# A change to a kernel

A Trainium2 kernel in raw Bass. Each change is traced through the code before it is run; then its result is given, and at the end why.

## The inputs

From the reference program:

~~~python
D_MODEL = 1024
BATCH = 1
SEQ = 256
DEPTH = 2
GRID_W = 64
CTX_LEN = 256
N_HEADS = 8
N_KV_HEADS = 2
HEAD_DIM = 64
GROUP = N_HEADS // N_KV_HEADS
ATTN_W = N_HEADS * HEAD_DIM
KV_W = N_KV_HEADS * HEAD_DIM
CONV_W = D_MODEL // 2
CONV_K = 3
WINDOW = 128
BLOCK = 128
D_FF = 2816
ROPE_THETA = 10000.0
EPS = 1e-6
N_MOD = 9
NEG_INF = -1e30
PROJ_SIZES = (ATTN_W, KV_W, KV_W, CONV_W, CONV_W, CONV_W, D_MODEL, D_MODEL)
PROJ_W = ATTN_W + 2 * KV_W + 3 * CONV_W + 2 * D_MODEL
kernel_name = 'hybrid_dit_gqa_sink_shortconv_macaron'
_drawn_inputs = setup_inputs
def setup_inputs(seed: int = 0) -> dict:
    key = jax.random.key(seed)
    ks = jax.random.split(key, 20)
    def nrm(k, shape, scale):
        return jax.random.normal(k, shape, jnp.float32) * scale
    return {
        'x': nrm(ks[0], (BATCH, SEQ, D_MODEL), 1.0),
        'c': nrm(ks[1], (BATCH, D_MODEL), 1.0),
        'ctx': nrm(ks[2], (BATCH, CTX_LEN, D_MODEL), 1.0),
        'c_ctx': nrm(ks[3], (D_MODEL,), 1.0),
        'w_ada': nrm(ks[4], (DEPTH, D_MODEL, N_MOD * D_MODEL), 0.5 * D_MODEL ** -0.5),
        'b_ada': nrm(ks[5], (DEPTH, N_MOD * D_MODEL), 0.02),
        'norm_w': 1.0 + nrm(ks[6], (DEPTH, 3, D_MODEL), 0.02),
        'ffn1_wi': nrm(ks[7], (DEPTH, D_MODEL, 2 * D_FF), D_MODEL ** -0.5),
        'ffn1_wo': nrm(ks[8], (DEPTH, D_FF, D_MODEL), D_FF ** -0.5),
        'w_in': nrm(ks[9], (DEPTH, D_MODEL, PROJ_W), D_MODEL ** -0.5),
        'conv_w': nrm(ks[10], (DEPTH, CONV_K, CONV_W), CONV_K ** -0.5),
        'sink': nrm(ks[11], (DEPTH, N_HEADS), 0.5),
        'w_oa': nrm(ks[12], (DEPTH, ATTN_W, D_MODEL), ATTN_W ** -0.5),
        'w_ob': nrm(ks[13], (DEPTH, CONV_W, D_MODEL), CONV_W ** -0.5),
        'w_out': nrm(ks[14], (DEPTH, D_MODEL, D_MODEL), D_MODEL ** -0.5),
        'ffn2_wi': nrm(ks[15], (DEPTH, D_MODEL, 2 * D_FF), D_MODEL ** -0.5),
        'ffn2_wo': nrm(ks[16], (DEPTH, D_FF, D_MODEL), D_FF ** -0.5),
        'final_norm_w': 1.0 + nrm(ks[17], (D_MODEL,), 0.02),
    }
def setup_inputs(seed=0):
    import zlib
    import numpy as np
    out = dict(_drawn_inputs(seed))
    spreads = {}
    factors = {'ctx': 3.357, 'norm_w': 4.582, 'sink': 8.0, 'final_norm_w': 2.88}
    for name, (base, spread) in spreads.items():
        noise = np.random.default_rng([zlib.crc32(name.encode()), seed]).standard_normal(out[name].shape)
        drawn = base * np.exp(spread * noise) if base else spread * noise
        out[name] = __import__('jax').numpy.asarray(drawn.astype(out[name].dtype))
    for name, factor in factors.items():
        out[name] = (out[name] * factor).astype(out[name].dtype)
    return out
~~~

## The kernel

This version passes the check below. Parts that the changes do not touch are left out, as marked.

~~~python
from contextlib import ExitStack
import numpy as np
import concourse.bass as bass
from concourse import mybir
P = 128
F32 = mybir.dt.float32
F32R = mybir.dt.float32r
ALU = mybir.AluOpType
ACT = mybir.ActivationFunctionType
AX_X = mybir.AxisListType.X
D = 1024
DC = D // P
SEQ = 256
CTX = 256
TOK = SEQ + CTX
DEPTH = 2
NMOD = 9
HEADS, KV_HEADS, HD = 8, 2, 64
# ... lines 19 to 23 left out
DFF = 2816
FC = DFF // P
GROUPS = FC // 2
# ... lines 27 to 36 left out
RING = 4
PIECE = 8 * P
V_NORM, V_CONV, V_FIN, V_C = 0, 48, 72, 80
V_BADA = 96
NVEC = V_BADA + DEPTH * NMOD * DC
def shape_constants():
# ... lines 43 to 54 left out
    return np.concatenate([np.cos(ang), np.sin(ang), rot, np.eye(P), np.full((P, P), 1.0 / D),
                           np.where(k <= q, 0.0, NEG), np.where(k >= q, 0.0, NEG)], axis=1).astype(np.float32)
N_CONST = 2 * SEQ + 5 * P
WI_P, WO_P, OA_P, OB_P, OUT_P = 4 * GROUPS, FC, CC, CC, DC
UNITS = ["kv", "q0", "q1", "c0", "u0", "b0", "c1", "u1", "b1"] + [f"g{i}" for i in range(8)]
PROJ_P = 2 * len(UNITS)
ACT_UNITS = [u for u, k in enumerate(UNITS) if k[0] in "qkcg"]
DVE_UNITS = [u for u, k in enumerate(UNITS) if k[0] in "ub"]
def piece_plan():
    first, n, ways = {}, 0, []
    for l in range(DEPTH):
        for name, count in (("wi1", WI_P), ("wo1", WO_P), ("proj", PROJ_P), ("oa", OA_P), ("ob", OB_P),
                            ("out", OUT_P), ("wi2", WI_P), ("wo2", WO_P)):
            first[name, l] = n
            ways += [4 if name == "proj" and 2 <= j < 6 else 2 if name == "oa" else 1 for j in range(count)]
            n += count
    at, loaded = [0] * RING, []
    for j, w in enumerate(ways):
        at[j % RING] += 16 * w
# ... lines 74 to 80 stand in the diff
    return (m + 4) % 8
def build(nc, x, c, ctx, c_ctx, w_ada, b_ada, norm_w, ffn1_wi, ffn1_wo, w_in, conv_w, sink, w_oa, w_ob, w_out,
          ffn2_wi, ffn2_wo, final_norm_w, consts, out):
    stack = ExitStack()
    with stack:
        def sb(name, shape, dt=F32):
            return stack.enter_context(nc.sbuf_tensor(name, shape, dt))
        def sem(name):
            return stack.enter_context(nc.semaphore(name))
        X = sb("X", [P, DC, TOK])
        hH = sb("hH", [P, DC, TOK], F32R)
        with ExitStack() as s:
            adaC = s.enter_context(nc.sbuf_tensor("adaC", [P, 4, D], F32))
        hL = sb("hL", [P, DC, TOK], F32R)
        raw = sb("raw", [P, RING, PIECE])
        wH = sb("wH", [P, RING, PIECE], F32R)
        wL = sb("wL", [P, RING, PIECE], F32R)
        T = sb("T", [P, 4, TOK])
        cst = sb("cst", [P, N_CONST])
        VT = sb("VT", [P, NVEC])
        mod = sb("mod", [P, DEPTH * NMOD, DC, 2])
        normA = sb("normA", [P, 3 * DEPTH, DC, 2])
        gateH = sb("gateH", [P, 3 * DEPTH, DC, 2])
        cact = sb("cact", [P, 2, DC])
        sinkP = sb("sinkP", [P, DEPTH * HEADS])
        sinkN = sb("sinkN", [P, DEPTH * HEADS])
# ... lines 107 to 109 left out
        with ExitStack() as r:
            adaA = r.enter_context(nc.sbuf_tensor("adaA", [P, 2, D], F32))
            with ExitStack() as s:
                GH = s.enter_context(nc.sbuf_tensor("GH", [P, FC, TOK], F32R))
                GL = s.enter_context(nc.sbuf_tensor("GL", [P, FC, TOK], F32R))
            with ExitStack() as s:
                s.enter_context(nc.sbuf_tensor("hidden_front", [P, FC - 4, TOK], F32))
                rowS = s.enter_context(nc.sbuf_tensor("rowS", [P, TOK], F32))
                s.enter_context(nc.sbuf_tensor("hidden_mid", [P, 3 + FC - 4, TOK], F32))
                adaB = s.enter_context(nc.sbuf_tensor("adaB", [P, 2, D], F32))
            with ExitStack() as s:
                s.enter_context(nc.sbuf_tensor("before_squares", [P, 36, TOK], F32))
                sqT = s.enter_context(nc.sbuf_tensor("sqT", [P, 4, TOK], F32))
            with ExitStack() as s:
                def mb(name, shape, dt=F32):
                    return s.enter_context(nc.sbuf_tensor(name, shape, dt))
                QH = mb("QH", [P, 4, TOK], F32R)
                QL = mb("QL", [P, 4, TOK], F32R)
                KH = mb("KH", [P, TOK], F32R)
                KL = mb("KL", [P, TOK], F32R)
                V32 = mb("V32", [P, TOK])
                VH = mb("VH", [P, 4, P], F32R)
                VL = mb("VL", [P, 4, P], F32R)
                YH = mb("YH", [P, CC, TOK], F32R)
                YL = mb("YL", [P, CC, TOK], F32R)
                GA = mb("GA", [P, DC, TOK])
                PTH = mb("PTH", [P, 3, TOK], F32R)
                PTL = mb("PTL", [P, 3, TOK], F32R)
                with ExitStack() as s2:
                    GB = s2.enter_context(nc.sbuf_tensor("GB", [P, DC, TOK], F32))
                cC = mb("cC", [P, 2, TOK])
                cU = mb("cU", [P, 2, 2, SEQ + 2])
                cY = mb("cY", [P, 2, TOK])
                ropeT = mb("ropeT", [P, 2, SEQ])
            with ExitStack() as s:
                xin = s.enter_context(nc.sbuf_tensor("xin", [P, 4, D], F32))
                vin = s.enter_context(nc.sbuf_tensor("vin", [P, 3, P], F32))
                ada0a = s.enter_context(nc.sbuf_tensor("ada0a", [P, 4, D], F32))
                s.enter_context(nc.sbuf_tensor("around_rows", [P, 9, P], F32))
                ada0b = s.enter_context(nc.sbuf_tensor("ada0b", [P, 8, D], F32))
            with ExitStack() as s:
                yout = s.enter_context(nc.sbuf_tensor("yout", [P, 2, D], F32))
        ps = [stack.enter_context(nc.psum_tensor(f"ps{i}", [P, TOK], F32)) for i in range(8)]
        cosT, sinT = cst[:, 0:SEQ], cst[:, SEQ:2 * SEQ]
        o = 2 * SEQ
        ada0 = [ada0a[:, k] for k in range(4)] + [ada0b[:, k] for k in range(8)] + [adaC[:, k] for k in range(4)]
        ada = [adaA[:, 0], adaA[:, 1], adaB[:, 0], adaB[:, 1]]
        rotM, ident, meanM, mask0, mask1 = (cst[:, o + j * P:o + (j + 1) * P] for j in range(5))
        loaded = [sem(f"loaded{i}") for i in range(RING)]
        hi_done = sem("hi_done")
        lo_done = sem("lo_done")
        w_used = sem("w_used")
        in_vec, in_x, in_c, in_sink = sem("in_vec"), sem("in_x"), sem("in_c"), sem("in_sink")
        ada0_loaded = [sem(f"ada0_loaded{i}") for i in range(4)]
        ada_loaded = [sem(f"ada_loaded{i}") for i in range(4)]
        ada_used = sem("ada_used")
# ... lines 166 to 169 left out
        ada_out = sem("ada_out")
        vec_T, vec_out, c_silu = sem("vec_T"), sem("vec_out"), sem("c_silu")
        x_T = sem("x_T")
# ... lines 173 to 180 left out
        h_hi, h_lo = sem("h_hi"), sem("h_lo")
# ... lines 182 to 211 left out
        def wait_chunk(eng, l, name, m):
# ... lines 213 to 215 left out
            else:
                pieces = {"wo1": WO_P, "oa": OA_P, "ob": OB_P, "out": OUT_P, "wo2": WO_P}[name]
                eng.wait_ge(w_used, FIRST[name, l] + pieces)
        squares = [T[:, m] for m in range(4)] + [sqT[:, m] for m in range(4)]
        SUM_TILES = (0, 1, 2, 4, 6)
        block = stack.enter_context(nc.Block())
        @block.sync
        def _(sp):
            sp.dma_start(vin[0:48, 0, :], norm_w.rearrange("l j (k p) -> (l j k) p", p=P)).then_inc(in_vec, 16)
            sp.dma_start(vin[V_CONV:72, 0, :], conv_w.rearrange("l j (k p) -> (l j k) p", p=P)).then_inc(in_vec, 16)
            sp.dma_start(vin[V_FIN:80, 0, :], final_norm_w.rearrange("(k p) -> k p", p=P)).then_inc(in_vec, 16)
            sp.dma_start(vin[V_C:88, 0, :], c.rearrange("b (k p) -> (b k) p", p=P)).then_inc(in_vec, 16)
            sp.dma_start(vin[88:96, 0, :], c_ctx.rearrange("(k p) -> k p", p=P)).then_inc(in_vec, 16)
# ... lines 229 to 242 stand in the diff
                else:
                    sp.wait_ge(lo_done, i * 4 + (n0 + j - RING + 1))
            def load_columns(n0, j, src, kh, col, i=0):
                slot_free(n0, j, i)
                s = (n0 + j) % RING
                sp.dma_start(raw[:, s, :].rearrange("p (k n) -> p k n", k=4),
                             src.rearrange("(k p) n -> p k n", p=P)[:, 4 * kh:4 * kh + 4, bass.ds(col, 2 * P)]
                             ).then_inc(loaded[s], 16)
            def load_rows(n0, j, src, k, i=0):
                slot_free(n0, j, i)
                s = (n0 + j) % RING
# ... lines 254 to 265 stand in the diff
                        load_rows(n0, j, wo, i * RING + j, i)
                for j in range(FC // RING * RING, FC):
                    load_rows(n0, j, wo, j)
            for l in range(DEPTH):
                ffn_loads(l, "1", ffn1_wi[l], ffn1_wo[l])
                n0 = FIRST["proj", l]
                wv = w_in[l].rearrange("(k p) n -> p k n", p=P)
                for u, kind in enumerate(UNITS[:9]):
                    i = int(kind[1]) if kind != "kv" else 0
                    for kh in range(2):
                        if kind[0] == "q":
                            n = n0 + 2 * u + kh
                            slot_free(n, 0)
                            dst = raw[:, n % RING, :].rearrange("p (k b r d) -> p k b r d", k=4, b=2, r=2)
                            for b in range(2):
                                for r in range(2):
                                    col = Q0 + (2 * i + b + 4 * r) * HD
                                    sp.dma_start(dst[:, :, b, r, :], wv[:, 4 * kh:4 * kh + 4, col:col + HD]
                                                 ).then_inc(loaded[n % RING], 16)
                        else:
                            col = {"k": K0, "b": B0, "c": C0, "u": U0}[kind[0]] + 2 * P * i
                            load_columns(n0 + 2 * u + kh, 0, w_in[l], kh, col)
                with sp.Fori(0, 4) as i:
                    for j in range(4):
                        load_columns(n0 + 18, j, w_in[l], j % 2, i * (4 * P) + (j // 2) * 2 * P + GA0, i)
                for b in range(4):
                    n = FIRST["oa", l] + b
                    slot_free(n, 0)
                    for r in range(2):
                        sp.dma_start(raw[r * HD:(r + 1) * HD, n % RING, :],
                                     w_oa[l, (b + 4 * r) * HD:(b + 4 * r + 1) * HD, :]).then_inc(loaded[n % RING], 16)
# ... lines 297 to 301 left out
            for tb in range(2):
                sp.wait_ge(fin_out, 2 * tb + 2)
                sp.dma_start(out[0, tb * P:(tb + 1) * P, :], yout[:, tb, :]).then_inc(stored, 16)
            sp.wait_ge(stored, 32)
        @block.gpsimd
        def _(pool):
            def load_ada(mi, k, base, i=None):
                l, j = mi
                need = 4 * base + k // 2 - 1
                if i is None:
                    wait(pool, ada_used, need)
                    src = w_ada[l, k * P:(k + 1) * P, j * D:(j + 1) * D]
                else:
# ... lines 315 to 321 stand in the diff
                load_ada((0, 2), k, 2)
            with pool.Fori(1, 7) as i:
                for k in range(DC):
                    load_ada((0, 2), k, 2, i)
            pool.wait_ge(m_lo, 8)
            with pool.Fori(0, NMOD) as i:
# ... lines 328 to 330 left out
        def _(pe):
            mm = nc.tensor.matmul
            def triple(dst, wa, wb, ra, rb, start, stop, group_check=True):
                kw = {} if group_check else {"skip_group_check": True}
                mm(dst, wa, ra, start=start, stop=False, **kw)
# ... lines 336 to 344 stand in the diff
                if p == 0:
                    if i is None:
                        wait(pe, row_out, base)
# ... lines 348 to 354 stand in the diff
                                  start=(p == 0), stop=(p == 3), skip_group_check=True)
                last.then_inc(ada_used, 1)
            def ada_turn(base, i=None):
                pe.wait_ge(row_out, base + 1 if i is None else i + (base + 1))
                if i is None:
                    wait(pe, ada_out, base)
                else:
                    pe.wait_ge(ada_out, i + base)
                for q in range(4):
                    last = nc.tensor.transpose(ps[6][:, q * P:(q + 1) * P], rowS[:, q * P:(q + 1) * P], ident)
                last.then_inc(ada_T, 1)
            def columns_piece(n0, j, banks, kh, t, i=0, v=None):
                s = (n0 + j) % RING
                pe.wait_ge(lo_done, i * 4 + (n0 + j + 1))
                for k in range(4):
                    kk = 4 * kh + k
                    ws = [slice(k * 2 * P + b * P, k * 2 * P + (b + 1) * P) for b in range(2)]
                    if v is not None:
                        pe.wait_ge(h_hi, h_count(v, kk))
                        for b, w in enumerate(ws):
                            mm(ps[banks + b][:, 0:t], wH[:, s, w], hH[:, kk, 0:t], start=(kk == 0), stop=False,
                               skip_group_check=True)
                            mm(ps[banks + b][:, 0:t], wL[:, s, w], hH[:, kk, 0:t], start=False, stop=False,
                               skip_group_check=True)
                        pe.wait_ge(h_lo, h_count(v, kk))
                        for b, w in enumerate(ws):
                            last = mm(ps[banks + b][:, 0:t], wH[:, s, w], hL[:, kk, 0:t], start=False,
                                      stop=(kk == DC - 1), skip_group_check=True)
                        continue
                    for b, w in enumerate(ws):
                        last = triple(ps[banks + b][:, 0:t], wH[:, s, w], wL[:, s, w], hH[:, kk, 0:t], hL[:, kk, 0:t],
                                      kk == 0, kk == DC - 1, False)
                last.then_inc(w_used, 1)
            def rows_piece(n0, j, k, ra, rb, t, start, stop, i=0, bank_wait=None):
                s = (n0 + j) % RING
                pe.wait_ge(lo_done, i * 4 + (n0 + j + 1))
                for m in range(DC):
                    if bank_wait is not None:
                        bank_wait(m)
                    last = triple(ps[bank_of(m)][:, 0:t], wH[:, s, m * P:(m + 1) * P], wL[:, s, m * P:(m + 1) * P],
                                  ra[:, bass.ds(k, 1), 0:t].rearrange("p a t -> p (a t)") if not isinstance(k, int) else ra[:, k, 0:t],
                                  rb[:, bass.ds(k, 1), 0:t].rearrange("p a t -> p (a t)") if not isinstance(k, int) else rb[:, k, 0:t],
# ... lines 397 to 399 left out
                last.then_inc(w_used, 1)
            def mean_squares(v):
                t = T_NORM[v]
                wait(pe, x_ready, x_count(v, 0))
                for i, m in enumerate(SUM_TILES):
# ... lines 405 to 416 left out
            def norm_pe(v):
                mean_squares(v)
                spread_roots(v)
            def ffn(f, v):
                l, name = f // 2, "12"[f % 2]
# ... lines 422 to 456 stand in the diff
                    pe.wait_ge(ada_out, ada0 + count)
                def bank_wait(m):
                    if m == 4:
                        pe.wait_ge(a_out, 2 * GROUPS * (f + 1))
                    if m == 6:
                        pe.wait_ge(g_silu, 2 * GROUPS * (f + 1))
                pe.wait_ge(g_lo, 2 * GROUPS * (f + 1) - 2)
                for j in range(RING):
                    rows_piece(n0, j, j, GH, GL, t, j == 0, False, bank_wait=bank_wait if j == 0 else None)
                with pe.Fori(1, FC // RING) as i:
                    for j in range(RING):
                        rows_piece(n0, j, i * RING + j, GH, GL, t, False, False, i)
                pe.wait_ge(g_lo, 2 * GROUPS * (f + 1))
                for j in range(FC // RING * RING, FC):
# ... lines 471 to 484 left out
            def scores(l, s):
# ... lines 486 to 490 left out
                for j in range(tiles(l)):
                    if s > 0:
                        pe.wait_ge(pt_lo, tile_count(l, s - 1, j))
                    for q in range(2 if j == 2 else 1):
# ... lines 495 to 497 left out
                        dst = ps[4 + j][:, 0:TOK] if j < 2 else ps[6][:, q * CTX:(q + 1) * CTX]
                        last = triple(dst, QH[rows, b, qs], QL[rows, b, qs], KH[rows, keys], KL[rows, keys], True, True)
                    last.then_inc(s_mm, 1)
            def transpose_probs(l, s):
                for j in range(tiles(l)):
                    pe.wait_ge(p_norm, tile_count(l, s, j))
                    for q in range(4):
                        src = T[:, j, q * P:(q + 1) * P] if j < 2 else \
# ... lines 506 to 508 left out
            def weigh_values(l, s):
# ... lines 510 to 512 left out
                for kb in range(4):
                    ks = slice(kb * P, (kb + 1) * P)
                    last = triple(ps[7][:, 0:SEQ].rearrange("p (t q) -> p t q", t=2), VH[:, kb, :], VL[:, kb, :],
                                  PTH[:, 0:2, ks], PTL[:, 0:2, ks], kb == 0, kb == 3)
                if l == 0:
                    for kb in range(2):
                        ks = slice(kb * CTX, (kb + 1) * CTX)
# ... lines 520 to 574 left out
            for m in range(DC):
                if m >= 4:
                    pe.wait_ge(x_ready, m - 3)
                for tb in range(4):
                    last = nc.tensor.transpose(ps[m % 4][:, tb * P:(tb + 1) * P], xin[:, tb, m * P:(m + 1) * P], ident)
                last.then_inc(x_T, 1)
            mean_squares(0)
            spread_roots(0)
# ... lines 583 to 592 stand in the diff
                mixers(l)
                norm_pe(3 * l + 2)
                ffn(2 * l + 1, 3 * l + 2)
                norm_pe(3 * l + 3)
            for m in range(DC):
# ... lines 598 to 602 left out
        def _(act):
            av = nc.scalar.activation
            def hi(n0, j=0, i=0):
                s = (n0 + j) % RING
                if n0 + j >= PIECES and isinstance(i, int):
                    return
                if isinstance(i, int):
                    act.wait_ge(loaded[s], LOADED[n0 + j + 4 * i])
                    wait(act, w_used, n0 + j + 4 * i - RING + 1)
                else:
                    act.wait_ge(loaded[s], i * 16 + LOADED[n0 + j])
                    act.wait_ge(w_used, i * 4 + (n0 + j - RING + 1))
                av(wH[:, s, :], raw[:, s, :], ACT.Copy).then_inc(hi_done, 1)
            def roots_act(v):
# ... lines 617 to 622 left out
                av(root[:, 0, 0:nb], ps[4][:, 0:nb], ACT.Sqrt, bias=epsT[:, 0:1]).then_inc(rms, 1)
            def shift_act(v, n0):
                t = T_NORM[v]
                shift = 9 * (v // 3) + 3 * (v % 3)
                for m in range(DC):
                    for hf in range(halves(t)):
                        c0 = h_count(v, m) - halves(t) + hf + 1
                        cs = slice(hf * SEQ, (hf + 1) * SEQ)
                        act.wait_ge(hp_done, c0)
                        av(hH[:, m, cs], T[:, m % 2, cs], ACT.Identity, bias=mod[:, shift, m, hf:hf + 1]).then_inc(h_hi, 1)
# ... lines 633 to 636 left out
            def silu_evac(f, t, i):
                static = isinstance(i, int)
                for b in range(2):
                    act.wait_ge(w_used, i * RING + (FIRST["wi" + "12"[f % 2], f // 2] + 4))
                    wait(act, g_lo, i * 2 + 2 * GROUPS * f)
                    av(T[:, 2 + b, 0:t], ps[2 + b][:, 0:t], ACT.Silu).then_inc(g_silu, 1)
                for b in range(2):
                    act.wait_ge(g_prod, i * 2 + (2 * GROUPS * f + b + 1))
                    if static:
                        dst = GH[:, 2 * i + b, 0:t]
                    else:
                        dst = GH[:, bass.ds(i * 2 + b, 1), 0:t].rearrange("p a t -> p (a t)")
                    av(dst, T[:, 2 + b, 0:t], ACT.Copy).then_inc(g_hi, 1)
            def ffn_act(f, v):
                l, name = f // 2, "12"[f % 2]
                t = T_NORM[v]
                n0 = FIRST["wi" + name, l]
# ... lines 654 to 660 stand in the diff
                    hi(n0, 3, i)
                    silu_evac(f, t, i - 1)
                    hi(n0, 4, i)
                    hi(n0, 5, i)
                    value_evac(i)
# ... lines 666 to 668 left out
                group(1)
                with act.Fori(2, GROUPS - 1) as i:
                    group(i)
                i = GROUPS - 1
# ... lines 673 to 680 left out
                with act.Fori(0, FC // RING) as i:
                    for j in range(RING):
                        hi(n0, 2 + j, i)
                for j in range(FC // RING * RING, FC):
                    hi(n0 + 2 + j)
            def mixers_act(l):
# ... lines 687 to 689 left out
                def probs(s):
# ... lines 691 to 698 left out
                    av(stat[:, 3, 0:nq], stat[:, 1, 0:nq], ACT.Exp, bias=sinkP[:, h:h + 1]).then_inc(p_exp, 1)
# ... lines 700 to 707 left out
                def unit_evac(u):
                    kind = UNITS[u]
                    act.wait_ge(w_used, n0 + 2 * u + 2)
# ... lines 711 to 771 left out
            av(cact[:].rearrange("p v k -> p (v k)"), VT[:, V_C:V_C + 16], ACT.Silu).then_inc(c_silu, 1)
# ... lines 773 to 786 left out
        def _(dve):
            tt, ts, stt = nc.vector.tensor_tensor, nc.vector.tensor_scalar, nc.vector.scalar_tensor_tensor
            steps = [0]
            def mark(ins):
                steps[0] += 1
                ins.then_inc(vec_step, 1)
            def settle():
                dve.wait_ge(vec_step, steps[0])
            def lo(n0, j=0, i=0):
                s = (n0 + j) % RING
                if n0 + j >= PIECES and isinstance(i, int):
                    return
                dve.wait_ge(hi_done, n0 + j + 1 if isinstance(i, int) else i * 4 + (n0 + j + 1))
                tt(wL[:, s, :], raw[:, s, :], wH[:, s, :].bitcast(F32), ALU.subtract).then_inc(lo_done, 1)
            def rows_evac(base, i=None):
                dve.wait_ge(ada_used, 4 * (base + 1) if i is None else i * 4 + 4 * (base + 1))
                if i is not None or base > 0:
                    dve.wait_ge(ada_T, base if i is None else i + base)
                nc.vector.tensor_copy(rowS[:], ps[5][:]).then_inc(row_out, 1)
# ... lines 806 to 818 stand in the diff
            def roots_dve(v):
                t = T_NORM[v]
                for m in SUM_TILES[2:]:
                    dve.wait_ge(sq_done, DC * v + m + 2)
                    tt(squares[m][:, 0:t], squares[m][:, 0:t], squares[m + 1][:, 0:t], ALU.add).then_inc(sq_pair, 1)
                dve.wait_ge(rms, v + 1)
                nb = 2 * t // P
                mark(nc.vector.reciprocal(root[:, 1, 0:nb], root[:, 0, 0:nb]))
                settle()
# ... lines 828 to 838 stand in the diff
                t = T_NORM[6]
                dve.wait_ge(rms_row, 7)
                for m in range(DC):
                    if m >= 2:
                        dve.wait_ge(fin_T, 2 * (m - 1))
                    stt(T[:, m % 2, 0:t], X[:, m, 0:t], VT[:, V_FIN + m:V_FIN + m + 1], ps[4][:, 0:t],
                        ALU.mult, ALU.mult).then_inc(fin_ready, 1)
            def scale_dve(v, n0):
                t = T_NORM[v]
                mi = 9 * (v // 3) + 3 * (v % 3)
                dve.wait_ge(rms_row, v + 1)
                def scaled(m):
                    for hf in range(halves(t)):
                        cs = slice(hf * SEQ, (hf + 1) * SEQ)
                        stt(T[:, m % 2, cs], X[:, m, cs], normA[:, v, m, hf:hf + 1], ps[4][:, cs],
                            ALU.mult, ALU.mult).then_inc(hp_done, 1)
                def low(m):
                    for hf in range(halves(t)):
                        cs = slice(hf * SEQ, (hf + 1) * SEQ)
                        dve.wait_ge(h_hi, h_count(v, m) - halves(t) + hf + 1)
                        stt(hL[:, m, cs], T[:, m % 2, cs], mod[:, mi, m, hf:hf + 1], hH[:, m, cs].bitcast(F32),
# ... lines 860 to 870 stand in the diff
                        lo(n0 + 3)
            def residual(r):
                t = T_AFTER[r]
                l, q = (r - 1) // 3, (r - 1) % 3
                mi = 9 * l + 3 * q + 2
                dve.wait_ge(ada_out, mi + 1)
                mark(ts(gateH[:, r - 1], mod[:, mi], 0.5, None, ALU.mult))
                settle()
                for m in range(DC):
                    wait_chunk(dve, l, ("wo1", "out", "wo2")[q], m)
                    for hf in range(halves(t)):
                        cs = slice(hf * SEQ, (hf + 1) * SEQ)
                        stt(X[:, m, cs], ps[bank_of(m)][:, cs], gateH[:, r - 1, m, hf:hf + 1], X[:, m, cs],
                            ALU.mult, ALU.add).then_inc(x_ready, 1)
            def product(f, t, i):
                for b in range(2):
                    dve.wait_ge(g_silu, i * 2 + (2 * GROUPS * f + b + 1))
                    dve.wait_ge(a_out, i * 2 + (2 * GROUPS * f + b + 1))
                    tt(T[:, 2 + b, 0:t], T[:, 2 + b, 0:t], T[:, b, 0:t], ALU.mult).then_inc(g_prod, 1)
                for b in range(2):
                    dve.wait_ge(g_hi, i * 2 + (2 * GROUPS * f + b + 1))
                    if isinstance(i, int):
                        high, low = GH[:, 2 * i + b, 0:t], GL[:, 2 * i + b, 0:t]
                    else:
                        high = GH[:, bass.ds(i * 2 + b, 1), 0:t].rearrange("p a t -> p (a t)")
                        low = GL[:, bass.ds(i * 2 + b, 1), 0:t].rearrange("p a t -> p (a t)")
                    tt(low, T[:, 2 + b, 0:t], high.bitcast(F32), ALU.subtract).then_inc(g_lo, 1)
            def ffn_dve(f, v):
                l, name = f // 2, "12"[f % 2]
                t = T_NORM[v]
                n0 = FIRST["wi" + name, l]
                def group(i, ada0=None):
                    if ada0 is not None:
                        rows_evac(ada0 - 1, i)
                    lo(n0, 2, i)
                    lo(n0, 3, i)
                    product(f, t, i - 1)
                    if ada0 is not None:
                        ada_evac(ada0 - 1, i)
                    lo(n0, 4, i)
# ... lines 911 to 922 stand in the diff
                lo(n0 + 4 * i + 3)
                product(f, t, i - 1)
                lo(n0 + 4 * i + 4)
                lo(n0 + 4 * i + 5)
                product(f, t, i)
                n0 = FIRST["wo" + name, l]
                with dve.Fori(0, FC // RING) as i:
                    for j in range(RING):
                        lo(n0, 2 + j, i)
                for j in range(FC // RING * RING, FC):
                    lo(n0 + 2 + j)
            def rope_dve(l, bis):
                t = TOK if l == 0 else SEQ
                for bi in bis:
# ... lines 937 to 939 left out
                    mark(tt(ropeT[:, bi % 2, :], ps[4 + o % 2][:, 0:SEQ], sinT, ALU.mult))
                    mark(tt(w, w, cosT, ALU.mult))
# ... lines 942 to 949 left out
            def conv_taps(l, pair):
                segs = 2 if l == 0 else 1
                for k in range(CONV_K):
                    for b in range(2):
                        tap = VT[:, V_CONV + (l * CONV_K + k) * CC + 2 * pair + b:][:, 0:1]
                        src = cU[:, b, 0:segs, k:k + SEQ]
                        dst = cY[:, b, 0:segs * SEQ].rearrange("p (s t) -> p s t", s=segs)
# ... lines 957 to 966 left out
            def mixers_dve(l):
# ... lines 968 to 972 left out
                def unit_evac(u):
                    kind = UNITS[u]
                    dve.wait_ge(w_used, n0 + 2 * u + 2)
                    banks = [ps[2 * (u % 2) + b] for b in range(2)]
                    if kind[0] == "u":
                        dve.wait_ge(proj_act, 26 * l + 2 * ACT_UNITS.index(u - 1) + 2)
                        for b in range(2):
                            tt(cU[:, b, 0:segs, 1:SEQ + 1], banks[b][:, 0:t].rearrange("p (s t) -> p s t", s=segs),
                               cC[:, b, 0:t].rearrange("p (s t) -> p s t", s=segs), ALU.mult).then_inc(proj_dve, 1)
                        dve.wait_ge(proj_dve, 8 * l + 2 * DVE_UNITS.index(u) + 2)
                        conv_taps(l, int(kind[1]))
                    else:
                        for b in range(2):
                            w = cY[:, b, 0:t]
                            tt(w, banks[b][:, 0:t], w, ALU.mult).then_inc(proj_dve, 1)
                def maxima(s):
# ... lines 989 to 992 left out
                    for j in range(tiles(l)):
                        if j == 2:
                            dve.wait_ge(s_mm, tile_count(l, s, 2))
                            nq, src = 2, ps[6][:].rearrange("p (q k) -> p q k", q=2)
                        else:
                            if j == 0:
                                settle()
                            nq, src = 1, ps[4 + j][:]
# ... lines 1001 to 1061 left out
                def branch_gate(m):
                    wait_chunk(dve, l, "ob", m)
                    stt(GB[:, m, 0:t], GB[:, m, 0:t], 1.0, ps[bank_of(m)][:, 0:t], ALU.add, ALU.mult
# ... lines 1065 to 1078 left out
                lo(FIRST["out", l] + 2)
                branch_sum(1)
                for m in range(1, DC):
                    if m + 1 < DC:
                        branch_sum(m + 1)
                    branch_low(m)
                    if m == 3:
                        lo(FIRST["out", l] + 3)
                for n in range(FIRST["out", l] + 4, FIRST["out", l] + DC + 2):
                    lo(n)
            nc.vector.memset(ps[5][:], 0.0).then_inc(bank5_zero, 1)
# ... lines 1090 to 1110 stand in the diff
                scale_vector(3 * l + 1)
                roots_dve(3 * l + 1)
                scale_dve(3 * l + 1, FIRST["proj", l])
                mixers_dve(l)
                residual(3 * l + 2)
# ... lines 1116 to 1118 left out
                scale_vector(3 * l + 2)
# ... lines 1120 to 1125 left out
            for tb in range(2):
                for half in range(2):
                    dve.wait_ge(fin_T, 2 * DC if half else DC - 1 + tb)
                    nc.vector.tensor_copy(yout[:, tb, half * TOK:(half + 1) * TOK], ps[2 * tb + half][:]
                                          ).then_inc(fin_out, 1)
_INS = ["x", "c", "ctx", "c_ctx", "w_ada", "b_ada", "norm_w", "ffn1_wi", "ffn1_wo", "w_in", "conv_w", "sink", "w_oa",
# ... lines 1132 to 1145 left out
~~~

## The check

Each version is built for the chip and then run in the instruction-level simulator with its race detector on. The run must end, and the outputs must be finite and agree with the reference within bounds. A version can fail by a data race, a semaphore race, a deadlock, NaN or inf, wrong values, a read of memory that it has not written, or a refusal by the build. The simulator fills memory that was never written with NaN and refuses most reads of bytes that still belong to an earlier tile.

## Change 1, to the kernel above

~~~diff
--- before.py
+++ after.py
@@ -74,7 +74,7 @@
         loaded.append(at[j % RING])
     return first, loaded, n
 FIRST, LOADED, PIECES = piece_plan()
-ADA_IN_FFN = {0: (2, 7), 1: (9, 9)}
+ADA_IN_FFN = {0: (2, 7, 1), 1: (9, 9, 0)}
 HEAD0 = 8
 STEP_HEAD = [b + 4 * r for b in range(4) for r in range(2)]
 def bank_of(m):
@@ -229,14 +229,18 @@
             for l in range(DEPTH):
                 sp.dma_start(vin[0:NMOD * DC, 1 + l, :],
                              b_ada[l].rearrange("(k p) -> k p", p=P)).then_inc(in_vec, 16)
+            sp.dma_start(sinkP[:], sink.rearrange("l h -> (l h)").partition_broadcast(P)).then_inc(in_sink, 16)
             sp.dma_start(cst[:], consts).then_inc(in_c, 16)
             sp.dma_start(xin[:, 0:2, :], x[0].rearrange("(t p) d -> p t d", p=P)).then_inc(in_x, 16)
             sp.dma_start(xin[:, 2:4, :], ctx[0].rearrange("(t p) d -> p t d", p=P)).then_inc(in_x, 16)
-            for i, dst in enumerate((ada0a[:], ada0b[:, 0:4], ada0b[:, 4:8], adaC[:])):
-                sp.dma_start(dst, w_ada[0].rearrange("(k p) n -> p k n", p=P)[:, 4 * (i % 2):4 * (i % 2) + 4,
-                                                                              (i // 2) * D:(i // 2 + 1) * D]
-                             ).then_inc(ada0_loaded[i], 16)
-            sp.dma_start(sinkP[:], sink.rearrange("l h -> (l h)").partition_broadcast(P)).then_inc(in_sink, 16)
+            def first_ada(h):
+                for kk, dst in enumerate((ada0a[:], ada0b[:, 0:4]) if h == 0 else (ada0b[:, 4:8], adaC[:])):
+                    for j in range(2):
+                        sp.dma_start(dst[:, :, j * TOK:(j + 1) * TOK],
+                                     w_ada[0].rearrange("(k p) n -> p k n", p=P)[:, 4 * kk:4 * kk + 4,
+                                                                                 j * D + h * TOK:j * D + (h + 1) * TOK]
+                                     ).then_inc(ada0_loaded[2 * h + kk], 16)
+            first_ada(0)
             def slot_free(n0, j, i=0):
                 if isinstance(i, int):
                     wait(sp, lo_done, n0 + j + 4 * i - RING + 1)
@@ -254,12 +258,16 @@
                 sp.dma_start(raw[:, s, :], src[bass.ds(k * P, P), :]).then_inc(loaded[s], 16)
             def ffn_loads(l, name, wi, wo):
                 n0 = FIRST["wi" + name, l]
-                def group(i):
-                    for j in range(4):
-                        load_columns(n0, j, wi, j % 2, i * (2 * P) + (j // 2) * DFF, i)
-                group(0)
+                def group(i, half):
+                    for j in range(2 * half, 2 * half + 2):
+                        load_columns(n0, j, wi, half, i * (2 * P) + (j % 2) * DFF, i)
+                group(0, 0)
+                if n0 == 0:
+                    first_ada(1)
+                group(0, 1)
                 with sp.Fori(1, GROUPS) as i:
-                    group(i)
+                    group(i, 0)
+                    group(i, 1)
                 n0 = FIRST["wo" + name, l]
                 with sp.Fori(0, FC // RING) as i:
                     for j in range(RING):
@@ -315,7 +323,7 @@
                     pool.wait_ge(ada_used, i * 4 + need)
                     src = w_ada[l, k * P:(k + 1) * P, bass.ds(i * D + j * D, D)]
                 pool.dma_start(ada[k % 4], src).then_inc(ada_loaded[k % 4], 16)
-            pool.wait_ge(loaded[1], 16)
+            pool.wait_ge(loaded[3], 16)
             for k in range(4):
                 pool.dma_start(ada[k], w_ada[0, k * P:(k + 1) * P, 2 * D:3 * D]).then_inc(ada_loaded[k], 16)
             for k in range(4, DC):
@@ -336,9 +344,10 @@
                 mm(dst, wa, rb, start=False, stop=False, **kw)
                 return mm(dst, wb, ra, start=False, stop=stop, **kw)
             def ada_pair(p, base, i=None):
+                first = i is None and base < 2
                 for k in (2 * p, 2 * p + 1):
-                    if base < 2:
-                        pe.wait_ge(ada0_loaded[2 * base + k // 4], 16)
+                    if first:
+                        pe.wait_ge(ada0_loaded[2 * base + k // 4], 32)
                         continue
                     count = 16 * (2 * (base - 2) + k // 4 + 1)
                     pe.wait_ge(ada_loaded[k % 4], count if i is None else i * 32 + count)
@@ -348,7 +357,7 @@
                     else:
                         pe.wait_ge(row_out, i + base)
                 for k in (2 * p, 2 * p + 1):
-                    src = ada0[8 * base + k] if base < 2 else ada[k % 4]
+                    src = ada0[8 * base + k] if first else ada[k % 4]
                     for h in range(2):
                         g = 2 * (k % 2) + h
                         last = mm(ps[5][32 * g:32 * g + 2, :], cact[:, :, k], src[:, h * TOK:(h + 1) * TOK],
@@ -422,35 +431,43 @@
                 t = T_NORM[v]
                 n0 = FIRST["wi" + name, l]
                 def group(i, ada_base=None, turn_base=None):
-                    if isinstance(i, int) and i == 0:
+                    static = isinstance(i, int)
+                    if static and i == 0:
                         wait(pe, x_ready, x_count(v, DC - 1))
                     else:
                         pe.wait_ge(a_out, i * 2 + 2 * GROUPS * f)
                     for j in range(4):
-                        if j == 2 and not (isinstance(i, int) and i == 0):
+                        if j == 1 and not (static and i == 0):
                             pe.wait_ge(g_silu, i * 2 + 2 * GROUPS * f)
-                        columns_piece(n0, j, 2 * (j // 2), j % 2, t, i,
-                                      v if isinstance(i, int) and i == 0 and j < 2 else None)
+                        columns_piece(n0, j, 2 * (j % 2), j // 2, t, i, v if static and i == 0 and j in (0, 2) else None)
                         if ada_base is not None:
-                            if isinstance(i, int):
+                            if static:
                                 ada_pair(j, ada_base + i)
                             else:
                                 ada_pair(j, ada_base, i)
                         if turn_base is not None and j == 0:
-                            if isinstance(i, int):
+                            if static:
                                 ada_turn(turn_base + i - 1)
                             else:
                                 ada_turn(turn_base - 1, i)
-                ada0, count = ADA_IN_FFN.get(f, (None, 0))
+                        if static and n0 == i == 0 and j < 2:
+                            ada_pair(2 * j, 1)
+                            ada_pair(2 * j + 1, 1)
+                            if j == 1:
+                                ada_turn(1)
+                ada0, count, g0 = ADA_IN_FFN.get(f, (None, 0, 0))
+                if g0:
+                    group(0)
                 if count:
                     pe.wait_ge(bank5_zero, f + 1)
-                group(0, ada0)
-                if count:
-                    with pe.Fori(1, count) as i:
-                        group(i, ada0, ada0)
-                    group(count, None, ada0)
-                if count + 1 < GROUPS:
-                    with pe.Fori(max(count, 0) + 1, GROUPS) as i:
+                    group(g0, ada0 - g0)
+                    with pe.Fori(g0 + 1, g0 + count) as i:
+                        group(i, ada0 - g0, ada0 - g0)
+                    group(g0 + count, None, ada0 - g0)
+                else:
+                    group(0)
+                if g0 + count + 1 < GROUPS:
+                    with pe.Fori(g0 + count + 1, GROUPS) as i:
                         group(i)
                 n0 = FIRST["wo" + name, l]
                 if count:
@@ -583,10 +600,9 @@
             pe.wait_ge(c_silu, 1)
             pe.wait_ge(bank5_zero, 1)
             pe.wait_ge(vec_out, 1)
-            for j in range(2):
-                for p in range(4):
-                    ada_pair(p, j)
-                ada_turn(j)
+            for p in range(4):
+                ada_pair(p, 0)
+            ada_turn(0)
             for l in range(DEPTH):
                 ffn(2 * l, 3 * l)
                 norm_pe(3 * l + 1)
@@ -654,7 +670,7 @@
                 n0w = n0
                 def value_evac(i):
                     for b in range(2):
-                        act.wait_ge(w_used, i * RING + (n0w + 2))
+                        act.wait_ge(w_used, i * RING + (n0w + 3))
                         av(T[:, b, 0:t], ps[b][:, 0:t], ACT.Copy).then_inc(a_out, 1)
                 def group(i):
                     hi(n0, 2, i)
@@ -806,13 +822,13 @@
             def ada_evac(base, i=None):
                 dve.wait_ge(ada_T, base + 1 if i is None else i + (base + 1))
                 if i is None:
-                    dst, bias = mod[:, base], VT[:, V_BADA + base * DC:V_BADA + (base + 1) * DC]
+                    dst = mod[:, 0:2, 4 * base:4 * base + 4]
+                    bias = VT[:, V_BADA:V_BADA + 2 * DC].rearrange("p (j k) -> p j k", j=2)[:, :, 4 * base:4 * base + 4]
                 else:
-                    dst = mod[:, bass.ds(i + base, 1)].rearrange("p a k v -> p (a k) v")
-                    bias = VT[:, bass.ds(i * DC + (V_BADA + base * DC), DC)]
-                dst = dst.rearrange("p (h q) v -> p h q v", h=2)
+                    dst = mod[:, bass.ds(i + base, 1)].rearrange("p a (h q) v -> p (a h) q v", h=2)
+                    bias = VT[:, bass.ds(i * DC + (V_BADA + base * DC), DC)].rearrange("p (h q) -> p h q", h=2)
                 part = ps[6][:].rearrange("p (q e h r) -> p h q e r", q=4, e=2, h=2)
-                bias = bias.rearrange("p (h q) -> p h q", h=2).unsqueeze(3).broadcast_to([P, 2, 4, 2])
+                bias = bias.unsqueeze(3).broadcast_to([P, 2, 4, 2])
                 tt(dst, part[:, :, :, 0, 0:2], bias, ALU.add).then_inc(ada_part, 1)
                 dve.wait_ge(ada_part, base + 1 if i is None else i + (base + 1))
                 tt(dst, part[:, :, :, 1, 0:2], dst, ALU.add).then_inc(ada_out, 1)
@@ -828,11 +844,13 @@
                 for tb in range(t // P):
                     ts(T[:, 2, tb * P:(tb + 1) * P], ident, root[:, 1, 2 * tb:2 * tb + 1], float(D),
                        ALU.mult, ALU.mult).then_inc(rms_diag, 1)
-            def scale_vector(v):
+            def scale_vector(v, need=None, ks=slice(0, DC)):
                 mi = 9 * (v // 3) + 3 * (v % 3)
-                dve.wait_ge(ada_out, mi + 2)
-                mark(stt(normA[:, v], mod[:, mi + 1], 1.0,
-                         VT[:, V_NORM + v * DC:V_NORM + (v + 1) * DC].unsqueeze(2).broadcast_to([P, DC, 2]),
+                dve.wait_ge(ada_out, mi + 2 if need is None else need)
+                nk = ks.stop - ks.start
+                mark(stt(normA[:, v, ks], mod[:, mi + 1, ks], 1.0,
+                         VT[:, V_NORM + v * DC + ks.start:V_NORM + v * DC + ks.stop].unsqueeze(2
+                                                                                 ).broadcast_to([P, nk, 2]),
                          ALU.add, ALU.mult))
                 settle()
             def final_scale():
@@ -860,11 +878,19 @@
                             ALU.add, ALU.subtract).then_inc(h_lo, 1)
                 scaled(0)
                 for m in range(DC):
+                    if v == 0 and m == 1:
+                        lo(1)
+                    if v == 0 and m == 3:
+                        low(m)
+                        rows_evac(1)
+                        ada_evac(1)
+                        scale_vector(0, 2, slice(4, DC))
                     if m + 1 < DC:
                         if m >= 1:
                             dve.wait_ge(h_lo, h_count(v, m - 1))
                         scaled(m + 1)
-                    low(m)
+                    if v > 0 or m != 3:
+                        low(m)
                     if m == 3:
                         lo(n0 + 2)
                     if m == 6:
@@ -911,12 +937,14 @@
                     lo(n0, 5, i)
                 lo(n0, 4)
                 lo(n0, 5)
-                ada0, count = ADA_IN_FFN.get(f, (None, 0))
+                ada0, count, g0 = ADA_IN_FFN.get(f, (None, 0, 0))
+                if g0:
+                    group(1)
                 if count:
-                    with dve.Fori(1, count + 1) as i:
-                        group(i, ada0)
-                if count + 1 < GROUPS - 1:
-                    with dve.Fori(count + 1, GROUPS - 1) as i:
+                    with dve.Fori(g0 + 1, g0 + count + 1) as i:
+                        group(i, ada0 - g0)
+                if g0 + count + 1 < GROUPS - 1:
+                    with dve.Fori(g0 + count + 1, GROUPS - 1) as i:
                         group(i)
                 i = GROUPS - 1
                 lo(n0 + 4 * i + 2)
@@ -1090,21 +1118,20 @@
             dve.wait_ge(vec_T, 1)
             nc.vector.tensor_copy(VT[:], ps[6][:, 0:NVEC]).then_inc(vec_out, 1)
             mark(nc.vector.memset(epsT[:], EPS))
-            dve.wait_ge(in_sink, 16)
-            mark(ts(sinkN[:], sinkP[:], -1.0, None, ALU.mult))
             for m in range(DC):
                 dve.wait_ge(x_T, m + 1)
                 nc.vector.tensor_copy(X[:, m, :], ps[m % 4][:]).then_inc(x_ready, 1)
             roots_dve(0)
+            dve.wait_ge(in_sink, 16)
+            mark(ts(sinkN[:], sinkP[:], -1.0, None, ALU.mult))
             dve.wait_ge(vec_out, 1)
             rows_evac(0)
             ada_evac(0)
-            rows_evac(1)
-            ada_evac(1)
+            scale_vector(0, 1, slice(0, 4))
             lo(0)
-            lo(1)
             for l in range(DEPTH):
-                scale_vector(3 * l)
+                if l > 0:
+                    scale_vector(3 * l)
                 scale_dve(3 * l, FIRST["wi1", l])
                 ffn_dve(2 * l, 3 * l)
                 residual(3 * l + 1)
~~~

### Trace

1. The hunks in order.
   - `ADA_IN_FFN` gains a third number `g0`: (2, 7, 1) and (9, 9, 0).
   - The SP prologue moves the `sinkP` load up. `first_ada(h)` loads `ada0a`, `ada0b` and `adaC` by column halves, two DMAs per `ada0_loaded` semaphore. Only `first_ada(0)` runs in the prologue.
   - `ffn_loads` reorders the pieces by K half, with `first_ada(1)` between pieces 1 and 2.
   - Pool waits on `loaded[3]`, not `loaded[1]`.
   - `ada_pair` gets `first`, and its wait becomes 32.
   - PE `group` changes its bank order and puts base 1's pairs and turn inside group 0.
   - The PE prologue keeps base 0 only.
   - `value_evac` waits for `n0w + 3`.
   - `ada_evac`, static form: `mod[:, 0:2, 4*base:4*base+4]`.
   - `scale_vector` takes a chunk range.
   - `scale_dve` gets `lo(1)` at m=1, and `rows_evac(1)`, `ada_evac(1)` and `scale_vector` at m=3.
   - `ffn_dve` uses `g0`. `sinkN` moves after `roots_dve(0)`.

2. Layout of the split modulation. For h=1, `first_ada` puts columns `j*D + 512 .. j*D + 1024` of w_ada into half j of each row. PE writes half h of the row into partitions 32g with g = 2(k%2)+h, so after the transposes column q*128 + 32g + r of `ps[6]` carries (q, e, h, r). `part` is "p h q e r", so h now names j and q the chunk. `dst` is [P, 2, 4, 2] over (j, chunk 4*base+q, v), and the bias view has the same j and chunk. Values and shapes agree. Each `ada0_loaded` gets two DMAs, 32 in all, so the full-count wait is right.

3. Piece order. SP loads j=0 value kh0, j=1 gate kh0, j=2 value kh1, j=3 gate kh1. PE uses banks `2 * (j % 2)` and kh `j // 2`, the same assignment. Bank 0 starts at kk=0 in j=0 and stops at kk=7 in j=2. The value sums are complete at w_used = 4i+3, which `value_evac` waits for. Banks 2 and 3 are first touched at j=1, and the `g_silu` wait moved to j==1. This closes.

4. Does a middle trip, say i=5, lock? ACT does hi 22 and hi 23 (w_used 19 and 20, all of group 4), then `silu_evac(4)`. That lets PE pass j=1. hi 24 needs w_used 21, hi 25 needs 22, and `value_evac(5)` needs 23, which is j=2. DVE's lo 22 comes before `product(4)`. No cycle there. The last trip, i=10, has the same offsets.

5. Does the start-up lock? DVE runs `rows_evac(0)`, `ada_evac(0)`, `scale_vector(0, 1, ...)`, `lo(0)`, scaled and low 0 to 2 with `lo(1)` at m=1, then `low(3)`, then `rows_evac(1)`, which waits for ada_used 8. PE at j=0 needs lo_done 1 and h_hi, h_lo for chunks 0..3, all given by `low(3)`. It then runs pairs 0 and 1 of base 1 (row_out 1), j=1 (lo_done 2), pairs 2 and 3, and `ada_turn(1)`, which needs row_out 2 and ada_out 1. `rows_evac(1)` supplies row_out 2 once ada_used reaches 8. `ada_evac(1)` then raises ada_out to 2, and `scale_vector(0, 2, slice(4, DC))` waits for it. No cycle.

6. Reads of `mod` by chunk. `scaled(0)` to `scaled(3)` follow the settle of the first normA half. `scaled(4)` follows the second. ACT's bias for chunk m follows `hp_done`. `low(4)` reads `mod` after DVE's wait for ada_out 2. These are ordered.

7. Where do the weights of base 1 live now that they are read later? `ada0` is `ada0a` (0..3), `ada0b` (4..11), `adaC` (12..15). Base 1 has k=0..3 in `ada0b[:, 4:8]` and k=4..7 in `adaC[:, 0:4]`. `adaC` is entered in `with ExitStack() as s:`, which ends at once, and the next line is `hL = sb("hL", [P, DC, TOK], F32R)`. The scope releases adaC's bytes and hL takes that place. Sizes: adaC 4*1024*4 = 16,384 bytes per partition, hL 8*512*4 = 16,384. They coincide: `hL[:, 0]` and `hL[:, 1]` are `adaC[:, 0]`, and `hL[:, 2]` and `hL[:, 3]` are `adaC[:, 1]`.

8. Who writes hL before PE reads adaC? `low(m)` ends in `stt(hL[:, m, cs], ...)`. For v=0, low(0) to low(3) run before `rows_evac(1)`, and PE itself demands them: `pe.wait_ge(h_lo, h_count(v, kk))` for kk=0..3 stands in piece j=0. Only after pieces 0 and 1 does PE run `ada_pair(2, 1)`, whose sources are `adaC[:, 0]` and `adaC[:, 1]`. So hL chunks 0..3 are always written before those weights are read. Earlier, both bases finished on PE before `scale_dve` began, because `rows_evac(1)` preceded it. That order is gone.

9. Does anything order the DMA into adaC against those writes? SP issues `first_ada(1)` after `group(0, 0)`. For j=0 and 1 `slot_free` has the non-positive counts -3 and -2, so nothing there follows the h work. The completion raises `ada0_loaded[3]`, and the wait for it printed in `ada_pair` is on PE, after piece 0. DVE's `low(0)` waits only for `h_hi`, whose printed producer waits for `hp_done`. No printed wait ties DVE to that DMA. The DMA write of `adaC[:, 0]` and the DVE write of `hL[:, 0]` hit the same bytes unordered. PE's reads of `hL[:, 0:4]` in piece 0 are likewise unordered with the DMA, since PE's wait for `ada0_loaded[3]` comes later.

10. Is there a harmless schedule? If the DMA lands first, low 0..3 overwrite k=4, 5 and the modulation is wrong. If it lands late, hL is replaced by raw weights. Neither timing serves both readers.

11. Remaining overlays, in units of TOK from the end of adaA. xin is 0..8, vin to 8.75, ada0a to 16.75, around_rows to 19, ada0b 19..35, rowS 18..19, sqT 36..40, adaB 40..44. GH is 0..22 and GL 22..44. `ada0b[:, 4:8]` at 27..35 is read in group 0, before `silu_evac(0)` and `product(0)` write G, since those follow w_used 4. With g0=1 the last turn on `rowS` is in group 8, and GH chunk 18 belongs to group 9. These close.

12. `sinkN` now runs after `roots_dve(0)`, which shifts its `vec_step` number. ACT's waits around epsT and sinkN are in lines left out, so this stays open and carries no weight.

13. Ranking: step 9 is met first and does not depend on timing, because the ordering edge is absent on every schedule. The wrong values of step 10 come with it. A deadlock was traced and not found. The race detector should report two unordered accesses to the bytes shared by adaC and hL. The forecast is a data race.

Verdict before the run: it fails with a data race (chance of passing: 4 in 100).

### Result

The version failed with a data race.

~~~text
RaceCondition: Single-core race (core 0)
WRITE(hL) without proper synchronization with prior op WRITE(adaC) that updates ada0_loaded3 to 16, but this WRITE only waited on ada0_loaded3 >= 0. The prior op is SDMA packets on HWDGE queue of SP (qSPDynamicHW) engines 0,1,2,3,4,5,6,7,8,9,10,11,12,13,14,15 (#19 on engine 0).
Prior Instruction I-71 :  SP DMACopy out=[dt.float32@adaC_set:[[4096, 128], [1024, 4], [1, 512]]] in=[dt.float32@in_w_ada_set+4719104:[[9216, 128], [1179648, 4], [1, 512]]] queue=qSPDynamicHW mode=Copy oob_is_err=True cce_op=AluOpType.bypass single_packet=False ant_dge_precooked=True  update:S[ada0_loaded3]+=16
Current Instruction I-9220 : DVE TensorScalarPtr wait:S[h_hi]>=1 out=[dt.float32r@hL_set:[[4096, 128], [1, 256]]] in=[dt.float32@T_set:[[2048, 128], [1, 256]], dt.float32@mod_set:[[288, 128], [1, 1]], dt.float32@hH_set:[[4096, 128], [1, 256]]] op0=AluOpType.add reverse0=False op1=AluOpType.subtract reverse1=False apply_transpose=False is_tensor_scalar_addr=False is_scalar_tensor_tensor=True is_tensor_tensor_scan=False negate_second_output=False  update:S[h_lo]++1
~~~

## Trying a fix

Step 9 found it: I-71 is the `adaC` load counted by `ada0_loaded3`, I-9220 is `low(0)` writing `hL`. Late weights need bytes free through group 0. `xin` offers four equal rows, provided SP first waits for all eight `x_T` increments.

~~~diff
--- before.py
+++ after.py
@@ -90,6 +90,4 @@
         X = sb("X", [P, DC, TOK])
         hH = sb("hH", [P, DC, TOK], F32R)
-        with ExitStack() as s:
-            adaC = s.enter_context(nc.sbuf_tensor("adaC", [P, 4, D], F32))
         hL = sb("hL", [P, DC, TOK], F32R)
         raw = sb("raw", [P, RING, PIECE])
@@ -153,5 +151,5 @@
         cosT, sinT = cst[:, 0:SEQ], cst[:, SEQ:2 * SEQ]
         o = 2 * SEQ
-        ada0 = [ada0a[:, k] for k in range(4)] + [ada0b[:, k] for k in range(8)] + [adaC[:, k] for k in range(4)]
+        ada0 = [ada0a[:, k] for k in range(4)] + [ada0b[:, k] for k in range(8)] + [xin[:, k] for k in range(4)]
         ada = [adaA[:, 0], adaA[:, 1], adaB[:, 0], adaB[:, 1]]
         rotM, ident, meanM, mask0, mask1 = (cst[:, o + j * P:o + (j + 1) * P] for j in range(5))
@@ -235,5 +233,5 @@
             sp.dma_start(xin[:, 2:4, :], ctx[0].rearrange("(t p) d -> p t d", p=P)).then_inc(in_x, 16)
             def first_ada(h):
-                for kk, dst in enumerate((ada0a[:], ada0b[:, 0:4]) if h == 0 else (ada0b[:, 4:8], adaC[:])):
+                for kk, dst in enumerate((ada0a[:], ada0b[:, 0:4]) if h == 0 else (ada0b[:, 4:8], xin[:])):
                     for j in range(2):
                         sp.dma_start(dst[:, :, j * TOK:(j + 1) * TOK],
@@ -264,4 +262,5 @@
                 group(0, 0)
                 if n0 == 0:
+                    sp.wait_ge(x_T, DC)
                     first_ada(1)
                 group(0, 1)
~~~

`hL` no longer shares bytes with a late load. The `x_T` wait follows every transpose out of `xin`, and those need nothing that SP issues later, so no cycle appears. `GH` covers `xin`, but ACT first writes it after `w_used` reaches 4, past base 1's pairs. No space is added. The failing run reached `low(0)`, so `sinkN`'s move did not block the first norm. A hidden fault after group 0 is the remaining risk. Chance of passing: 85 in 100.

The patched version failed with a data race.

~~~text
RaceCondition: Single-core race (core 0)
READ(raw) without proper synchronization with prior op WRITE(raw) that updates loaded2 to 32, but this READ only waited on loaded2 >= 16. The prior op is SDMA packets on HWDGE queue of SP (qSPDynamicHW) engines 0,1,2,3,4,5,6,7,8,9,10,11,12,13,14,15 (#25 on engine 0).
Prior Instruction I-106 :  SP DMACopy out=[dt.float32@raw_set+2048:[[4096, 128], [256, 4], [1, 256]], R64[SP_bcreg0_lo:SP_bcreg0_hi]] in=[dt.float32@in_ffn1_wi_set:R[SP_tmp_104][[5632, 128], [720896, 4], [1, 256]], R64[SP_bcreg0_lo:SP_bcreg0_hi]] queue=qSPDynamicHW mode=Copy oob_is_err=True cce_op=AluOpType.bypass single_packet=False ant_dge_precooked=True  update:S[loaded2]+=16
[cut]
~~~

### A second try, on top of the first

The first fault is gone and another that it hid now shows. I-106 is SP's load of piece 6 into `raw` slot 2 (offset 2048): `LOADED[6]` is 32, `LOADED[2]` is 16. The message is cut before the reader. ACT's `hi` counts `4 * i` in both forms, so the reader must be `lo`. The change's `if g0:` then `group(1)` on DVE is its first static call with nonzero `i`. `lo(n0, 2, 1)` waits for `n0 + j + 1`, so `hi_done` 3, where piece 6 needs 7; pieces 7, 8 and 9 slip alike. At 3, only piece 2's load is covered. The wait has to count `4 * i` in the static form too. Mending `lo` covers all four calls of `group(1)`; the printed static waits in `slot_free`, `hi`, `columns_piece` and `product` already count `i`.

~~~diff
--- before.py
+++ after.py
@@ -812,5 +812,5 @@
                 if n0 + j >= PIECES and isinstance(i, int):
                     return
-                dve.wait_ge(hi_done, n0 + j + 1 if isinstance(i, int) else i * 4 + (n0 + j + 1))
+                dve.wait_ge(hi_done, i * 4 + (n0 + j + 1))
                 tt(wL[:, s, :], raw[:, s, :], wH[:, s, :].bitcast(F32), ALU.subtract).then_inc(lo_done, 1)
             def rows_evac(base, i=None):
~~~

`lo(n0, 2, 1)` now waits for `hi_done` 7, which follows ACT's wait for `loaded2` at 32. Calls with `i` at 0 and calls whose `i` is not an int keep their counts. ACT's `hi` for piece 6 needs `w_used` 3, which PE reaches in group 0, so the larger count adds no cycle. The relocated weights passed group 0 without a report. What remains is a fault later in the shifted modulation trips, whose counts agree when recounted. Chance of passing: 88 in 100.

The patched version passed the check.

The pass confirms both repairs together in the simulator; no chip ran the patched version. The first repair alone met the second fault, and the second was not run alone. That the transposes out of `xin` need nothing that SP issues later rests partly on PE lines that are left out; the pass settles it in the simulator. They cure the faults. `sp.wait_ge(x_T, DC)` also holds back the `ada0b[:, 4:8]` loads and pieces 2 and 3, which do not use `xin`, so that overlap is given up; waiting only before the `xin` loads would leave the `ada0b` loads free. The second fault could instead be mended in the calls of `group` wherever `i` is an int, by passing `n0 + 4 * i` with no `i`.

## Why change 1 failed

The race rule comes from the first message: a write must be ordered, by its own wait or through other waits, after the completion of an earlier DMA on SP's queue to the same bytes. Before the change, DVE's `rows_evac(1)` stood ahead of `scale_dve`, so the loads and PE's reads of `adaC` were over before any write of `hL`.

The second message gives the rule for the second fault: a read must be ordered, directly or through other waits such as `hi_done`, after the completion of an earlier load on SP's queue into the bytes that it reads. The message is cut before its reader; the pass, with only the wait in `lo` changed, bears out that it was `lo`. Before the change, DVE reached trip 1 inside `Fori`, and the loop form of the wait in `lo` counted `i * 4`.

A chip would be harmed (not run). `low(0)` to `low(3)` precede PE's reads of k=4 and 5, so a DMA that lands first loses those weights. One that lands late leaves weights in `hL`, which the later groups read.

The trace in hindsight. The forecast was right. Step 9 decided it, on the overlap of step 7 and the order of step 8. Step 9's other pair, PE's reads of `hL[:, 0:4]` against the DMA, is not in the message, so the run leaves it untested.

The trace missed a second fault. Step 4 followed a middle trip, where `lo` gets a loop value and counts it. The `if g0:` call that the change adds to `ffn_dve` makes trip 1 static, and no step recounted `lo` in that form.

The start-up of step 5 and the doubt of step 12 rest partly on lines that are left out. The patched version keeps the change's start-up order on DVE and PE and the move of `sinkN`, so its pass settles both in the simulator.

To carry over. When a load or its last read is moved later, list the buffers that share its bytes through closed allocation scopes. Check that the later owner's first write is still ordered after both, directly or through other waits, since the wait that ordered them may have moved too. When a loop trip is peeled into a static call, recount each wait of its helpers in the static form.
